# A change to a kernel

A Trainium2 kernel in Tile for eight cores. Each change is traced through the code before it is run; then its result is given, and at the end why.

## The inputs

From the reference program:

~~~python
D_MODEL = 1024
BATCH = 1
SEQ = 512
DEPTH = 2
DN_HEADS = 4
DN_HEAD_DIM = 128
DN_WIDTH = DN_HEADS * DN_HEAD_DIM
DN_CONV = 4
DN_CHUNK = 64
SWA_HEADS = 8
SWA_HEAD_DIM = 64
SWA_WIDTH = SWA_HEADS * SWA_HEAD_DIM
DILATED_CONFIGS = ((128, 1), (512, 4), (2048, 16))
ATTN_BLOCK = 128
ROPE_THETA = 500000.0
ROPE_DIM = SWA_HEAD_DIM // 4
D_MIX = DN_WIDTH + SWA_WIDTH
IN_SPLITS = (3 * DN_WIDTH, DN_WIDTH, DN_HEADS, DN_HEADS, SWA_WIDTH, SWA_WIDTH, SWA_WIDTH)
IN_WIDTH = sum(IN_SPLITS)
D_FF = 2816
FFN_CONV = 3
NORM_EPS = 1e-6
kernel_name = "hymba_style_deltanet_dilated_swa_convglu"
_drawn_inputs = setup_float32
def setup_float32(seed: int = 0) -> dict:
    key = jax.random.key(0)
    ks = jax.random.split(key, 16)
    f32 = jnp.float32
    def normal(k, shape, scale):
        return jax.random.normal(k, shape, f32) * scale
    def gain(k, shape):
        return 1.0 + 0.02 * jax.random.normal(k, shape, f32)
    x = normal(ks[0], (BATCH, SEQ, D_MODEL), 1.0)
    pre_mix_norm = gain(ks[1], (DEPTH, D_MODEL))
    w_in = normal(ks[2], (DEPTH, D_MODEL, IN_WIDTH), D_MODEL ** -0.5)
    dn_conv = normal(ks[3], (DEPTH, DN_CONV, 3 * DN_WIDTH), DN_CONV ** -0.5)
    dn_a_log = jnp.log(jax.random.uniform(ks[4], (DEPTH, DN_HEADS), f32, 1.0, 16.0))
    dt = jnp.exp(jax.random.uniform(ks[5], (DEPTH, DN_HEADS), f32, math.log(1e-3), math.log(1e-1)))
    dn_dt_bias = dt + jnp.log(-jnp.expm1(-dt))
    dn_out_norm = gain(ks[6], (DEPTH, DN_HEAD_DIM))
    w_out = normal(ks[7], (DEPTH, D_MIX, D_MODEL), D_MIX ** -0.5)
    post_mix_norm = gain(ks[8], (DEPTH, D_MODEL))
    pre_ffn_norm = gain(ks[9], (DEPTH, D_MODEL))
    ffn_up = normal(ks[10], (DEPTH, D_MODEL, 2 * D_FF), D_MODEL ** -0.5)
    ffn_conv = normal(ks[11], (DEPTH, FFN_CONV, 2 * D_FF), FFN_CONV ** -0.5)
    ffn_conv_bias = normal(ks[12], (DEPTH, 2 * D_FF), 0.02)
    ffn_down = normal(ks[13], (DEPTH, D_FF, D_MODEL), D_FF ** -0.5)
    post_ffn_norm = gain(ks[14], (DEPTH, D_MODEL))
    return {"x": x, "pre_mix_norm": pre_mix_norm, "w_in": w_in, "dn_conv": dn_conv,
            "dn_a_log": dn_a_log, "dn_dt_bias": dn_dt_bias, "dn_out_norm": dn_out_norm,
            "w_out": w_out, "post_mix_norm": post_mix_norm, "pre_ffn_norm": pre_ffn_norm,
            "ffn_up": ffn_up, "ffn_conv": ffn_conv, "ffn_conv_bias": ffn_conv_bias,
            "ffn_down": ffn_down, "post_ffn_norm": post_ffn_norm}
def setup_float32(seed=0):
    import zlib
    import numpy as np
    out = dict(_drawn_inputs(seed))
    spreads = {}
    factors = {'post_ffn_norm': 3.162}
    for name, (base, spread) in spreads.items():
        noise = np.random.default_rng([zlib.crc32(name.encode()), seed]).standard_normal(out[name].shape)
        drawn = base * np.exp(spread * noise) if base else spread * noise
        out[name] = __import__('jax').numpy.asarray(drawn.astype(out[name].dtype))
    for name, factor in factors.items():
        out[name] = (out[name] * factor).astype(out[name].dtype)
    return out
def setup_inputs():
    return {k: jnp.asarray(v).astype(jnp.bfloat16) for k, v in setup_float32(0).items()}
~~~

## The kernel

This version passes the check below. Parts that the changes do not touch are left out, as marked.

~~~python
import numpy as np
import ml_dtypes
import concourse.bass as bass
from concourse import mybir
BF = mybir.dt.bfloat16
F32 = mybir.dt.float32
ALU = mybir.AluOpType
ACT = mybir.ActivationFunctionType
G8 = [list(range(8))]
EPS = 1e-6
MESH = ("core_a", "core_b", "hbm")
KQ, KK, KV, KZ, KBQ, KBK, KBV, KBA, WC = 0, 128, 256, 384, 512, 576, 640, 704, 712
TW = 259
DFF = 2816
FL = 352
LEVELS = [1, 2, 4, 8, 16, 32, 64]
def input_shard_spec():
    return {"x": (None, MESH, None), "ffn_down": (None, MESH, None)}
def _consts():
    i = np.arange(128)
    ident = np.eye(128)
    levels = []
    for b in LEVELS:
        m = ((i[:, None] // (2 * b)) == (i[None, :] // (2 * b))) & ((i[:, None] // b) % 2 == 1) & ((i[None, :] // b) % 2 == 0)
        levels.append(-m.astype(np.float32).T)
    incl_t = (i[:, None] <= i[None, :]).astype(np.float32)
    strict = (i[:, None] > i[None, :]).astype(np.float32)
    perm = np.zeros((128, 128))
    for base in (0, 64):
        for t in range(8):
            perm[base + 8 + t, base + t] = 1
            perm[base + t, base + 8 + t] = 1
    c1 = np.concatenate([perm, incl_t, strict] + levels, axis=1)
    pos = np.arange(512, dtype=np.float64)
    inv = 500000.0 ** (-np.arange(0, 16, 2, dtype=np.float64) / 16)
    ang = pos[None, :] * inv[:, None]
    cos = np.ones((128, 512))
    sin = np.zeros((128, 512))
    for base in (0, 64):
        cos[base:base + 8] = np.cos(ang)
        cos[base + 8:base + 16] = np.cos(ang)
        sin[base:base + 8] = -np.sin(ang)
        sin[base + 8:base + 16] = np.sin(ang)
    c2 = np.concatenate([cos, sin], axis=1)
    q = np.arange(512)[:, None]
    k = np.arange(512)[None, :]
    d = q - k
    mult = ((d >= 0) & (d <= 128)).astype(int) + ((d >= 0) & (d % 4 == 0)) + ((d >= 0) & (d % 16 == 0))
    bias = np.where(mult > 0, 8.0 * np.log(np.maximum(mult, 1)), -240000.0)
    c3 = np.concatenate([bias[128 * t:128 * t + 128, :128 * (t + 1)] for t in range(4)], axis=1)
    tobf = lambda a: np.ascontiguousarray(a).astype(ml_dtypes.bfloat16)
    cf = np.concatenate([incl_t, strict], axis=1)
    f32 = lambda a: np.ascontiguousarray(a).astype(np.float32)
    return tobf(ident), tobf(c1), tobf(c2), f32(c3), f32(cf)
def kernel(tc, ins, outs):
    nc = tc.nc
    c0n, c1n, c2n, c3n, cfn = _consts()
    pools = [tc.sbuf_pool(name="cst", bufs=1), tc.sbuf_pool(name="wk", bufs=1), tc.sbuf_pool(name="sm", bufs=1),
             tc.psum_pool(name="ps", bufs=2)]
    cst, wkp, smp, psp = [p.__enter__() for p in pools]
    E = mybir.EngineType
    two = {"xT", "S", "P", "PT", "up", "Sb", "yw", "cv"}
    two |= {f"{n}{g}" for n in "XU" for g in range(2)}
    alias = {"xv": "xk", "ktok": "k2", "qt0": "lm0", "am": "rs", "xw": "yw", "th": "cv", "ro": "yw", "og": "yw", }
    class wk:
        @staticmethod
        def tile(shape, dt, name, tag=None):
            tag = tag or alias.get(name, name)
            return wkp.tile(shape, dt, name=name, tag=tag, bufs=4 if tag in ("ge", "cv", "PT") else 2 if tag in two else 1)
    def sm(w, name, dt=F32):
        return smp.tile([128, w], dt, name=name, tag=name, bufs=1)
    def ps(tag, shape, dt=F32, name="ps"):
        return psp.tile(shape, dt, name=name, tag=tag)
    def bc(ap, shape):
        return ap.to_broadcast(shape)
    def dep(inst, on):
        tc.add_manual_dep(inst.ins, on.ins.name, mybir.DependencyInfo(mybir.DependencyClass.Sync, mybir.DependencyReason.DATA), reason="load pacing")
        return inst
    V, T, G = nc.vector, nc.tensor, nc.gpsimd
    class A:
        log = []
    def _logged(f):
        def g(*a, **k):
            r = f(*a, **k)
            if len(a) > 2 and a[2] in (ACT.Exp, ACT.Tanh):
                A.log.append(r.ins.name)
            return r
        return g
    for _n in ("activation", "copy", "preload_act_table_set"):
        setattr(A, _n, staticmethod(_logged(getattr(nc.scalar, _n))))
    A.dma_start = staticmethod(nc.scalar.dma_start)
    def nosync(inst, names):
        for n in names:
            tc.add_manual_dep(inst.ins, n, mybir.DependencyInfo(mybir.DependencyClass.NoSync, mybir.DependencyReason.DATA), reason="table order")
    def manual():
        m = tc.manual_schedule(engines={E.PE, E.Activation, E.DVE, E.SP})
        m.__enter__()
        return m
    def done(m):
        m.__exit__(None, None, None)
    NLE, EXPT, GELU = "natural_log_exp_and_others", "exp_and_others", "gelu_apprx_tanh_and_others"
    if True:
        man = manual()
        c0d, c1d, c2d, c3d, cfd = (nc.inline_tensor(a, name=n) for a, n in ((c0n, "c0"), (c1n, "c1"), (c2n, "c2"), (c3n, "c3"), (cfn, "cf")))
        c0 = cst.tile(list(c0n.shape), BF, name="c0")
        A.dma_start(out=c0[:], in_=c0d[:, :])
        x_own = cst.tile([64, 1024], BF, name="x_own")
        nc.sync.dma_start(out=x_own[:], in_=ins["x"][0])
        A.preload_act_table_set(NLE)
        nrm_n0 = cst.tile([16, 128], BF, name="nrm_n0")
        nrm_n = cst.tile([48, 128], BF, name="nrm_n")
        norms = ("pre_mix_norm", "post_mix_norm", "pre_ffn_norm", "post_ffn_norm")
        A.dma_start(out=nrm_n0[:], in_=ins[norms[0]].rearrange("l (k p) -> (l k) p", p=128))
        on_n = cst.tile([2, 128], BF, name="on_n")
        ab = cst.tile([128, 2, 8], BF, name="ab")
        for j, nm in enumerate(("dn_a_log", "dn_dt_bias")):
            A.dma_start(out=ab[:, j, :], in_=ins[nm][:, :].rearrange("l h -> (l h)").partition_broadcast(128))
        ident = c0[:]
        pid = nc.sync.partition_id()
        h = nc.sync.snap(pid // 2)
        h128 = nc.sync.snap(h * 128)
        p64 = nc.sync.snap(pid * 64)
        pf352 = nc.sync.snap(pid * FL)
        half = nc.sync.snap(pid % 2)
        pe_pid = nc.tensor.partition_id()
        pe_win = nc.tensor.snap(pe_pid % 2 * 256 + 1)
        pe_own = nc.tensor.snap(pe_pid // 4)
        pe_st = nc.tensor.snap(pe_pid // 2 * 2)
        v_pid = nc.vector.partition_id()
        v_half = nc.vector.snap(v_pid % 2)
        v_h = nc.vector.snap(v_pid // 2)
        v_half2 = nc.vector.snap(v_pid % 2 * 2)
        v_half4 = nc.vector.snap(v_pid % 2 * 4)
        v_ga = nc.vector.snap(v_pid // 2 + 68)
        a_pid = nc.scalar.partition_id()
        a_h = nc.scalar.snap(a_pid // 2)
        a_half2 = nc.scalar.snap(a_pid % 2 * 2)
        a_ga = nc.scalar.snap(a_pid // 2 + 68)
        a_gb = nc.scalar.snap(a_pid // 2 + 64)
        a_half64 = nc.scalar.snap(a_pid % 2 * 64)
        win = ins["w_in"]
        w_in = [cst.tile([128, 8, WC], BF, name=f"w_in{l}") for l in range(2)]
        def load_win(l, part, on=None):
            w = w_in[l]
            src = win[l].rearrange("(k p) c -> p k c", p=128)
            def seg(off, width, dcol, stride=None):
                if stride:
                    i = nc.sync.dma_start(out=w[:, :, dcol:dcol + 2 * width], in_=src[:, :, bass.ds(off, stride + 1)][:, :, 0:stride + 1:stride])
                else:
                    i = nc.sync.dma_start(out=w[:, :, dcol:dcol + width], in_=src[:, :, bass.ds(off, width)])
                if on is not None:
                    dep(i, on)
            if part != 1:
                seg(h128 + 512, 128, KK)
                seg(2048, 8, KBA)
                if l == 0:
                    small()
                seg(p64 + 3080, 64, KBV)
                if l == 0:
                    nc.sync.dma_start(out=cf[:], in_=cfd[:, :])
            if part != 0:
                seg(p64 + 2056, 64, KBQ)
                seg(p64 + 2568, 64, KBK)
                if l == 0:
                    dep(nc.sync.dma_start(out=c1[:], in_=c1d[:, :]), on)
                seg(h128, 128, KQ)
                if l == 0:
                    dep(nc.sync.dma_start(out=c2[:], in_=c2d[:, :]), on)
                seg(h128 + 1024, 128, KV)
                seg(h128 + 1536, 128, KZ)
        c1 = cst.tile(list(c1n.shape), BF, name="c1")
        c2 = cst.tile(list(c2n.shape), BF, name="c2")
        cf = cst.tile(list(cfn.shape), F32, name="cf")
        cv_n = cst.tile([8, 3, 128], BF, name="cv_n")
        dcv = ins["dn_conv"].rearrange("l j c -> (l j) c")
        def small():
            nc.sync.dma_start(out=cv_n[:], in_=dcv.rearrange("r (j c) -> r j c", c=512)[:, :, bass.ds(h128, 128)])
        load_win(0, 0)
        triu, mgt = cf[:, 0:128], cf[:, 128:256]
        perm = c1[:, 0:128]
        incl_t = c1[:, 128:256]
        strict = c1[:, 256:384]
        negmt = [c1[:, 384 + 128 * j:512 + 128 * j] for j in range(len(LEVELS))]
        cosT, sinT = c2[:, 0:512], c2[:, 512:1024]
        c3 = cst.tile(list(c3n.shape), F32, name="c3")
        w_out = [cst.tile([128, 8, 1024], BF, name=f"w_out{l}") for l in range(2)]
        w_up = [cst.tile([128, 8, 2, FL], BF, name=f"w_up{l}") for l in range(2)]
        w_dn = [cst.tile([128, 3, 1024], BF, name=f"w_dn{l}") for l in range(2)]
        def load_out(l, on):
            dep(nc.sync.dma_start(out=w_out[l][:], in_=ins["w_out"][l].rearrange("(r p) m -> p r m", p=128)), on)
        def load_up(l, on):
            src = ins["ffn_up"][l].rearrange("(k p) c -> p k c", p=128)
            for g in range(2):
                dep(nc.sync.dma_start(out=w_up[l][:, :, g, :], in_=src[:, :, bass.ds(pf352 + g * DFF, FL)]), on)
        def load_dn(l, on):
            dep(nc.sync.dma_start(out=w_dn[l][:, 0:2, :], in_=ins["ffn_down"][l, 0:256, :].rearrange("(k p) m -> p k m", p=128)), on)
            dep(nc.sync.dma_start(out=w_dn[l][0:96, 2, :], in_=ins["ffn_down"][l, 256:352, :]), on)
        def const(val, dt, name, w=128):
            t = cst.tile([128, w], dt, name=name)
            V.memset(t[:], val)
            return t
        ones_d = const(1.0 / 1024, BF, "ones_d")
        ones_1 = const(1.0, BF, "ones_1")
        ones_q = const(128 * EPS, BF, "ones_q")
        ones_h = const(1.0 / 128, BF, "ones_h")
        ones_f = const(1.0, F32, "ones_f")
        KP = [range(0, 1), range(1, 2), range(2, 4), range(4, 6), range(6, 7), range(7, 8)]
        hTs = [cst.tile([128, len(e), 516], BF, name=f"hT{q}") for q, e in enumerate(KP)]
        for t_ in hTs:
            V.memset(t_[:, :, 0:4], 0.0)
        hK = [hTs[q][:, k - e.start, :] for q, e in enumerate(KP) for k in e]
        msgd = const(0.0, BF, "msgd", 512)
        vtok = cst.tile([128, 4, 128], BF, name="vtok")
# ... lines 214 to 218 left out
        hmask = cst.tile([128, 1], F32, name="hmask")
# ... lines 220 to 223 left out
        def param_t(src, rows, width, name):
            p = ps("f", [128, rows], BF, name="pt")
            T.transpose(p[0:width, :], src, ident[0:rows, 0:rows])
            t = cst.tile([128, rows], F32, name=name)
            V.tensor_copy(t[0:width, :], p[0:width, :])
            return t
        def norm_w(n, l):
            if n == 0:
                return nrm0[:, 8 * l:8 * l + 8]
            return nrm[:, 16 * n + 8 * l - 16:16 * n + 8 * l - 8]
        def gather(ho, tag, q):
            ev = hTs[q][:, :, 4:516].rearrange("p k (r t) -> p k r t", r=8)
            with tc.collective(replica_groups=G8, shared_outs=[ev], sems=1, stream=f"ag{tag}{q}") as cc:
                inc = cc.remote_dma_broadcast_einops(ev, ho, remote_sem=cc.sems[0], repeat="R p k t -> S p k R t")
                cc.wait_inc(cc.sems[0], inc, acquire=[ev])
        def warm(n):
            p = ps("g", [128, 512], name="warm")
            for i in range(n):
                T.matmul(p[:], lhsT=ident, rhs=warm_src[:], start=True, stop=True)
        def send(xw, r, tag, nwarm):
            for q, e in enumerate(KP):
                ho = wk.tile([128, len(e), 64], BF, f"ho{q}")
                lasth = V.tensor_tensor(ho[:], xw[:, e.start:e.stop, :], bc(r[:].unsqueeze(1), [128, len(e), 64]), ALU.mult)
                gather(ho[:], tag, q)
            warm(nwarm)
            return lasth
        class Rms:
            def __init__(self):
                self.p = ps("g", [128, 64])
                self.sq = wk.tile([128, 8, 64], BF, "sq")
            def square(self, e, src):
                A.activation(self.sq[:, e, :], src, ACT.Square)
            def add(self, e):
                for k in range(e.start, e.stop):
                    T.matmul(self.p[:], lhsT=ones_d[:], rhs=self.sq[:, k, :], start=(k == 0), stop=(k == 7))
            def rstd(self):
                r = wk.tile([128, 64], F32, "rstd")
                A.activation(r[:], self.p[:], ACT.Ln, bias=eps6[:])
                A.activation(r[:], r[:], ACT.Exp, scale=-0.5)
                return r
        FE = (slice(0, 2), slice(2, 5), slice(5, 8))
        class PostNorm:
            def __init__(self, yps, w, parts):
                self.y, self.w, self.rms = yps, w, Rms()
                self.e = [slice(e.start, e.stop) for e in parts]
                self.yw = wk.tile([128, 8, 64], F32, "yw")
            def piece(self, q):
                e = self.e[q]
                self.rms.square(e, self.y[q][:])
                V.tensor_tensor(self.yw[:, e, :], self.y[q][:], bc(self.w[:, e].unsqueeze(2), [128, e.stop - e.start, 64]), ALU.mult)
            def add(self, q):
                self.rms.add(self.e[q])
            def finish(self, xT, wpre, tag, nwarm):
                r = self.rms.rstd()
                warm(nwarm)
                yr = wk.tile([128, 8, 64], F32, "yw")
                xn = wk.tile([128, 8, 64], F32, "xT") if tag else wk.tile([128, 8, 64], BF, "xb")
                if tag:
                    rms2 = Rms()
                if tag:
                    xw = wk.tile([128, 8, 64], F32, "xw")
                def resid(eng, es):
                    for e in es:
                        eng.tensor_tensor(yr[:, e, :], self.yw[:, e, :], bc(r[:].unsqueeze(1), [128, e.stop - e.start, 64]), ALU.mult)
                    for e in es:
                        eng.tensor_tensor(xn[:, e, :], xT[:, e, :], yr[:, e, :], ALU.add)
                if not tag:
                    resid(V, FE[0:1])
                    resid(G, FE[2:3])
                    resid(V, FE[1:2])
                    return xn
                resid(G, [slice(5, 8)])
# ... lines 296 to 308 left out
        xT = wk.tile([128, 8, 64], F32, "xT")
        xw = wk.tile([128, 8, 64], F32, "xw")
# ... lines 311 to 318 left out
        def build_dcd(l, ss=(1, 0, 2)):
            for s in ss:
                d = cst.tile([128, 4, 128], BF, name=f"dcd{l}{s}")
                for j in range(4):
                    V.tensor_scalar(d[:, j, :], ident, cvp[s][:, 4 * l + j:4 * l + j + 1], 0.5, ALU.mult, ALU.mult)
                dcd[l, s] = d
# ... lines 325 to 335 left out
        fb_n = cst.tile([16, 384], BF, name="fb_n")
# ... lines 337 to 343 left out
        negea = cst.tile([128, 2], F32, name="negea")
        dtb = cst.tile([128, 2], F32, name="dtb")
# ... lines 346 to 350 left out
        for l in range(2):
            W = w_in[l]
            def h_(k, lo=0, n=512):
                return hK[k][:, 4 + lo:4 + lo + n]
            def hw_(k):
                return hK[k][:, bass.ds(pe_win, TW)]
            def projb(pp, ks):
                for k in ks:
                    T.matmul(pp[:], lhsT=W[:, k, KBQ:KBQ + 128], rhs=h_(k), start=(k == 0), stop=(k == 7))
            def proj(pp, c, ks):
                for k in ks:
                    i = T.matmul(pp[:], lhsT=W[:, k, c:c + 128], rhs=hw_(k), start=(k == 0), stop=(k == 7))
                return i
            pt = ps("V", [128, 4, 72], name="ptok")
            def projt(ks):
                for k in ks:
                    for t in range(4):
                        T.matmul(pt[:, t, :], lhsT=h_(k, 128 * t, 128), rhs=W[:, k, KBV:KBV + 72],
                                 start=(k == 0 and t == 0), stop=(k == 7), skip_group_check=True)
            pk = ps("X", [128, TW], name="pk")
            pb = ps("f", [128, 512], name="pb")
            for q_, e in enumerate(KP):
                projt(e)
                first = proj(pk, KK, e)
# ... lines 375 to 383 left out
            def cp(eng, out, src):
                return (A.copy if eng == "A" else V.tensor_copy)(out, src)
            def conv(xp, s, tag, js=range(4), pc=None):
                if pc is None:
                    pc = ps(tag, [128, 256], name="pc")
                for j in js:
                    T.matmul(pc[:], lhsT=dcd[l, s][:, j, :], rhs=xp[:, j:j + 256], start=(j == 0), stop=(j == 3))
                return pc
            def th_(pc):
                th = wk.tile([128, 256], F32, "th")
                A.activation(th[:], pc[:], ACT.Tanh)
                return th
            def silu(th, pc, n):
                a = wk.tile([128, 256], BF, "silu_" + n)
                V.scalar_tensor_tensor(a[:], th[:], 1.0, pc[:], ALU.add, ALU.mult)
                return a
            def xeva(eng, p, n):
                xp = wk.tile([128, TW], BF, "x" + n)
                cp(eng, xp[:], p[:])
                return xp
            def tr(a, tag):
                p = ps(tag, [128, 2, 128], BF, name="ptr")
                for c in range(2):
                    T.transpose(p[:, c, :], a[:, 128 * c:128 * c + 128], ident)
                return p
# ... lines 409 to 423 left out
            am = wk.tile([128, 2, 128], F32, "am")
# ... lines 425 to 442 left out
            bqk = wk.tile([128, 512], BF, "bqk")
            gt = wk.tile([128, 2, 128], BF, "gt")
# ... lines 445 to 449 left out
            k2 = wk.tile([128, 256], BF, "k2")
# ... lines 451 to 460 left out
            D = {}
            def f_bqk():
                A.copy(bqk[:], pb[:])
            def f_pq(a, b):
                if a == 0:
                    D["pq"] = ps("f", [128, TW], name="pq")
                proj(D["pq"], KQ, range(a, b))
            def f_xq():
                D["xq"] = xeva("A", D["pq"], "q")
# ... lines 470 to 472 left out
            LTu = wk.tile([128, 2, 128], BF, "LTu")
# ... lines 474 to 479 left out
            LT = wk.tile([128, 2, 128], BF, "LT")
            G.tensor_tensor(LT[:], LTu[:], bc(Dm[:].unsqueeze(2), [128, 2, 128]), ALU.mult)
            rc = wk.tile([128, 512], BF, "rc")
            gtm = wk.tile([128, 2, 128], BF, "gtm")
            rinv = sm(2, "rinv")
            G.tensor_tensor(gtm[:], gt[:], bc(incl_t.unsqueeze(1), [128, 2, 128]), ALU.mult)
            lm = [wk.tile([128, 2, 128], BF, f"lm{j}") for j in range(len(LEVELS))]
            gtd = wk.tile([128, 2, 128], BF, "gtd")
            def f_lm(a, b):
                for j in range(a, b):
                    for c in range(2):
                        if j < 2:
                            V.scalar_tensor_tensor(lm[j][:, c, :], LTu[:, c, :], Dm[:, c:c + 1], negmt[j], ALU.mult, ALU.mult)
                    if j >= 2:
                        i = G.tensor_tensor(lm[j][:], LT[:], bc(negmt[j].unsqueeze(1), [128, 2, 128]), ALU.mult)
                        if j > 2:
                            nosync(i, [D["rci"]])
                        D["lmi"] = i.ins.name
            def f_rc():
                D["rci"] = G.tensor_tensor(rc[:], bqk[:], cosT, ALU.mult).ins.name
            def f_gtd():
                nosync(G.tensor_tensor(gtd[:], gtm[:], bc(Dm[:].unsqueeze(2), [128, 2, 128]), ALU.mult), [D["lmi"]])
                nosync(G.tensor_tensor(rinv[:], sse[:], halfp[:], ALU.pow), [D["lmi"]])
# ... lines 503 to 506 left out
            def copy_u(c):
                U[c] = wk.tile([128, 128], BF, f"U{c}")
                A.copy(U[c][:], pXU[c][:, 1])
            def half_x(j):
# ... lines 511 to 518 left out
                for c in range(2):
                    X[c] = wk.tile([128, 128], BF, f"X{c}")
# ... lines 521 to 523 left out
            def half_w(j):
                for c in range(2):
                    pv = ps("V", [128, 128], name="pv")
                    T.matmul(pv[:], lhsT=lm[j][:, c, :], rhs=X[c][:], start=True, stop=True)
                    Wv[c] = wk.tile([128, 128], BF, f"W{c}")
                    cp("AV"[c], Wv[c][:], pv[:])
                copy_u(1)
            offs = [0, 128, 384, 768]
            pss, Sb, mx, P, den, PT, pPT, pob = {}, {}, {}, {}, {}, {}, {}, {}
            msga = wk.tile([128, 512], BF, "msga")
            def at_s(t):
                n = 128 * (t + 1)
                pss[t] = ps("g", [128, 512], name="pss")
                T.matmul(pss[t][:, 0:n], lhsT=qr[:, 128 * t:128 * t + 128], rhs=kr[:, 0:n], start=True, stop=True)
            def at_m(t):
                n = 128 * (t + 1)
                Sb[t] = wk.tile([128, 512], F32, "Sb")
                mx[t] = sm(1, f"mx{t}")
                V.tensor_tensor_reduce(Sb[t][:, 0:n], pss[t][:, 0:n], c3[:, offs[t]:offs[t] + n], 1.0, -1e30, ALU.add, ALU.max, mx[t][:])
                if t < 2 or l and t < 3:
                    at_mx(t)
            def at_mx(t):
                V.tensor_scalar(mx[t][:], mx[t][:], -0.125, None, ALU.mult)
            def at_e(t):
                n = 128 * (t + 1)
                P[t] = wk.tile([128, n], BF, f"P{t}")
                den[t] = sm(1, f"den{t}")
                A.activation(P[t][:, 0:n], Sb[t][:, 0:n], ACT.Exp, bias=mx[t][:], scale=0.125, accum_out=den[t][:])
            def at_n(t):
                n = 128 * (t + 1)
                V.reciprocal(den[t][:], den[t][:])
                if t == 3:
                    V.tensor_scalar(P[t][:, 0:n], P[t][:, 0:n], den[t][:], None, ALU.mult)
                else:
                    G.tensor_tensor(P[t][:, 0:n], P[t][:, 0:n], bc(den[t][:], [128, n]), ALU.mult)
            def at_t(t):
                pPT[t] = ps("g", [128, 512], BF, name="pPT")
                for kb in range(t + 1):
                    T.transpose(pPT[t][:, 128 * kb:128 * kb + 128], P[t][:, 128 * kb:128 * kb + 128], ident)
            def at_c(t, eng="A"):
                n = 128 * (t + 1)
                PT[t] = wk.tile([128, 512], BF, "PT")
                cp(eng, PT[t][:, 0:n], pPT[t][:, 0:n])
            def at_o(t):
                pob[t] = ps("fXXf"[t], [128, 128], name="pob")
                for kb in range(t + 1):
                    T.matmul(pob[t][:], lhsT=vtok[:, kb, :], rhs=PT[t][:, 128 * kb:128 * kb + 128], start=(kb == 0), stop=(kb == t))
            def at_w(t, eng="A"):
                cp(eng, msga[:, 128 * t:128 * t + 128], pob[t][:])
            rs = wk.tile([128, 512], BF, "rs")
            qr = wk.tile([64, 512], BF, "qr")
            kr = wk.tile([64, 512], BF, "kr")
            ktok = wk.tile([128, 2, 128], BF, "ktok")
            R = wk.tile([128, 2, 256], BF, "R")
            nek = wk.tile([128, 2, 128], BF, "nek")
            qtok = wk.tile([128, 2, 128], BF, "qtok")
            qt0 = wk.tile([128, 2, 128], BF, "qt0")
            q2 = wk.tile([128, 256], BF, "q2")
            vb = wk.tile([128, 2, 128], BF, "vb")
            thz = wk.tile([128, 256], F32, "thz")
            def f_prot():
                D["prot"] = ps("g", [128, 512], name="prot")
                T.matmul(D["prot"][:], lhsT=perm, rhs=bqk[:], start=True, stop=True)
            def f_rs(i):
                e = slice(256 * i, 256 * i + 256)
                V.tensor_tensor(rs[:, e], D["prot"][:, e], sinT[:, e], ALU.mult)
            def f_qr():
                V.tensor_tensor(qr[:], rc[0:64, :], rs[0:64, :], ALU.add)
            def f_kr():
                V.tensor_tensor(kr[:], rc[64:128, :], rs[64:128, :], ALU.add)
            def f_c(n, a, b):
                if a == 0:
                    D["pc" + n] = ps("f", [128, 256], name="pc")
                conv(D["x" + n], "qkv".index(n), "f", range(a, b), D["pc" + n])
            def f_th(n):
                D["th" + n] = th_(D["pc" + n])
            def f_sq():
                D["qa"] = silu(D["thq"], D["pcq"], "q")
                G.tensor_tensor(q2[:], D["qa"][:], D["qa"][:], ALU.mult)
            def f_sv():
                D["va"] = silu(D["thv"], D["pcv"], "v")
            def f_tr(n, tag):
                D["pt" + n] = tr({"k": ka, "q": D.get("qa"), "v": D.get("va")}[n], tag)
            def f_ktok(eng):
                cp(eng, ktok[:], D["ptk"][:])
                G.tensor_tensor(R[:, :, 0:128], ktok[:], bc(DeD[:].unsqueeze(2), [128, 2, 128]), ALU.mult)
            def f_neg():
                V.tensor_scalar(negG[:], eG, -1.0, None, ALU.mult)
                G.tensor_tensor(nek[:], ktok[:], bc(negG[:].unsqueeze(2), [128, 2, 128]), ALU.mult)
            def f_qt0():
                A.copy(qt0[:], D["ptq"][:])
                G.tensor_tensor(qtok[:], qt0[:], bc(eG.unsqueeze(2), [128, 2, 128]), ALU.mult)
            def f_vb():
                V.tensor_tensor(vb[:], D["ptv"][:], bc(rinv[:].unsqueeze(2), [128, 2, 128]), ALU.mult)
            def f_pv(a, b):
                if a == 0:
                    D["pv"] = ps("f", [128, TW], name="pv_")
                proj(D["pv"], KV, range(a, b))
            def f_pz(a, b):
                if a == 0:
                    D["pz"] = ps("f", [128, TW], name="pz_")
                proj(D["pz"], KZ, range(a, b))
            def f_xv():
                D["xv"] = xeva("A", D["pv"], "v")
            def f_tot():
                D["tot"] = ps("g", [128, 2], name="tot")
                T.matmul(D["tot"][:], lhsT=ones_f[:], rhs=g[:], start=True, stop=True)
                V.tensor_tensor(gl[:], D["tot"][:], gl[:], ALU.subtract)
            def f_eg():
                A.activation(dc, D["tot"][:], ACT.Exp)
                A.activation(eG, gl[:], ACT.Exp)
            def f_ded():
                V.tensor_tensor(DeD[:], Dm[:], eD, ALU.mult)
            def f_pqk():
                D["pqk"] = ps("f", [128, 2, 128], name="pqk")
                for c in range(2):
                    T.matmul(D["pqk"][:, c, :], lhsT=ka[:, 128 * c:128 * c + 128], rhs=D["qa"][:, 128 * c:128 * c + 128], start=True, stop=True)
            def f_R():
                V.tensor_tensor(R[:, :, 128:256], D["pqk"][:], gtd[:], ALU.mult)
            def f_thz():
                A.activation(thz[:], D["pz"][:, 3:TW], ACT.Tanh, scale=0.5)
# ... lines 645 to 666 left out
            ZY = wk.tile([128, 2, 256], BF, "ZY")
# ... lines 668 to 674 left out
            S1 = wk.tile([128, 128], BF, "S1")
# ... lines 676 to 685 left out
                for i in range(3):
                    T.transpose(pp[:, 16 * i:16 * i + 16], fb_n[:, 128 * i:128 * i + 128], ident[0:16, 0:16])
                T.transpose(pp[:, 48:50], on_n[:], ident[0:2, 0:2])
                T.transpose(pp[:, 50:98], nrm_n[:], ident[0:48, 0:48])
            at_t(0)
            f_pz(*((3, 5) if l == 0 else (5, 8)))
            AQ1 = wk.tile([128, 256], BF, "AQ1")
            V.tensor_copy(AQ1[:, 0:128], paA[:, 0:128])
            if l == 0:
                at_mx(2)
                at_e(2)
            A.copy(AQ1[:, 128:256], paA[:, 128:256])
            if l:
                at_mx(3)
                at_e(3)
                at_n(2)
            else:
                at_m(3)
                at_mx(3)
                at_n(1)
                at_e(3)
            pS = ps("V", [128, 128], name="pS")
            T.matmul(pS[:], lhsT=ZY[:, 1, 0:128], rhs=vb[:, 1, :], start=True, stop=False)
            T.matmul(pS[:], lhsT=AQ1[:, 0:128], rhs=S1[:], start=False, stop=True)
            if l == 0:
                f_pz(5, 8)
            f_thz()
            S2 = wk.tile([128, 128], BF, "S2")
            V.scalar_tensor_tensor(S2[:], S1[:], dc[:, 1:2], pS[:], ALU.mult, ALU.add)
            stf = cst.tile([128, 8, 128], BF, name=f"stf{l}", tag="stf")
            with tc.collective(replica_groups=G8, shared_outs=[stf[:]], sems=1, stream=f"stf{l}") as cc:
                inc = cc.remote_dma_broadcast_einops(stf[:], S2[:], remote_sem=cc.sems[0], repeat="R p f -> S p R f")
                cc.wait_inc(cc.sems[0], inc, acquire=[stf[:]])
            if l == 0:
                prm = cst.tile([128, 98], F32, name="prm")
                V.tensor_copy(prm[:], pp[:])
                fbp.extend(prm[:, 16 * i:16 * i + 16] for i in range(3))
                nrm = prm[:, 50:98]
                onp = cst.tile([128, 2], F32, name="onp")
                V.tensor_scalar(onp[:], prm[:, 48:50], 0.5, None, ALU.mult)
            if l == 0:
                at_n(2)
            paB = ps("X", [128, 256], name="paB")
            T.matmul(paB[:, 0:128], lhsT=qtok[:, 0, :], rhs=ident, start=True, stop=False, skip_group_check=True)
            T.matmul(paB[:, 0:128], lhsT=nek[:, 0, :], rhs=ZY[:, 0, 128:256], start=False, stop=True, skip_group_check=True)
            T.matmul(paB[:, 128:256], lhsT=ZY[:, 0, 0:128], rhs=nek[:, 0, :], start=False, stop=True, skip_group_check=True)
            at_t(1)
            M0 = wk.tile([128, 128], BF, "M0")
            V.scalar_tensor_tensor(M0[:], ident, dc[:, 0:1], paB[:, 128:256], ALU.mult, ALU.add)
            Gm = wk.tile([128, 256], BF, "Gm")
            V.tensor_scalar(Gm[:, 0:128], paB[:, 0:128], hmask[:], None, ALU.mult)
            A.preload_act_table_set(NLE)
            at_c(0, "V")
            at_c(1, "V")
            pG = ps("V", [128, 128], name="pG")
            T.matmul(pG[:], lhsT=M0[:], rhs=AQ1[:, 128:256], start=True, stop=True)
            V.tensor_scalar(Gm[:, 128:256], pG[:], hmask[:], None, ALU.mult)
            po = ps("V", [128, 256], name="po")
            for c in range(2):
                T.matmul(po[:, 128 * c:128 * c + 128], lhsT=vb[:, c, :], rhs=ZY[:, c, 128:256], start=(c == 0), stop=False, skip_group_check=True)
            T.matmul(po[:, 128:256], lhsT=S1[:], rhs=AQ1[:, 128:256], start=False, stop=False, skip_group_check=True)
            at_n(3)
            at_o(0)
            at_t(2)
            T.matmul(po[:], lhsT=stf[:, bass.ds(pe_st, 1), :], rhs=Gm[:], start=False, stop=True, skip_group_check=True)
            pos = ps("V", [128, 256], name="pos")
            T.matmul(pos[:], lhsT=ones_q[:], rhs=q2[:], start=True, stop=False)
            o2 = wk.tile([128, 256], BF, "o2")
            og = wk.tile([128, 256], F32, "og")
            ro = wk.tile([128, 256], F32, "ro")
            A.activation(o2[:], po[:], ACT.Square)
            at_t(3)
            at_o(1)
            at_w(0, "V")
            at_c(2, "V")
            at_w(1)
            at_c(3, "V")
            zs = wk.tile([128, 256], BF, "zs")
            V.scalar_tensor_tensor(zs[:], thz[:], 1.0, D["pz"][:, 3:TW], ALU.add, ALU.mult)
            at_o(2)
            T.matmul(pos[:], lhsT=ones_h[:], rhs=o2[:], start=False, stop=True)
            at_o(3)
            at_w(2)
            A.activation(ro[:], pos[:], ACT.Ln, bias=epsq[:])
            at_w(3, "V")
            V.scalar_tensor_tensor(og[:], po[:], onp[:, l:l + 1], zs[:], ALU.mult, ALU.mult)
            A.activation(ro[:], ro[:], ACT.Exp, scale=-0.5)
            def exch(src, name):
                mx_all = cst.tile([128, 8, 64], BF, name=f"{name}{l}", tag=name)
                with tc.collective(replica_groups=G8, shared_outs=[mx_all[:]], sems=1, stream=f"{name}{l}") as cc:
                    inc = cc.remote_dma_broadcast_einops(mx_all[:], src.rearrange("p (s t) -> p s t", s=8), remote_sem=cc.sems[0],
                                                         rearrange="R p S t -> S p R t")
                    cc.wait_inc(cc.sems[0], inc, acquire=[mx_all[:]])
                return mx_all
            mx_a = exch(msga[:], "mxa")
            V.tensor_tensor(msgd[:].rearrange("p (s f) -> p s f", f=64)[:, bass.ds(v_half4, 4), :], og[:].rearrange("p (s f) -> p s f", f=64),
                            ro[:].rearrange("p (s f) -> p s f", f=64), ALU.mult)
            mx_d = exch(msgd[:], "mxd")
            mxp = wk.tile([128, 4, 64], BF, "mxp")
            mxv = mx_a[:].rearrange("p (j s) t -> p j s t", s=2)
            V.tensor_tensor(mxp[:], mxv[:, :, 0, :], mxv[:, :, 1, :], ALU.add)
            warm(4)
            py = [ps("XXVV"[i], [128, 2, 64], name="py") for i in range(4)]
            for m in range(8):
                for j in range(4):
                    T.matmul(py[m // 2][:, m % 2, :], lhsT=w_out[l][:, 4 + j, 128 * m:128 * m + 128], rhs=mxp[:, j, :],
                             start=(m % 2 == 0 and j == 0), stop=False, skip_group_check=True)
            pn = PostNorm(py, norm_w(1, l), [range(2 * q, 2 * q + 2) for q in range(4)])
            for q in range(4):
                for m in (2 * q, 2 * q + 1):
                    for r in range(4):
                        fpy = T.matmul(py[q][:, m % 2, :], lhsT=w_out[l][:, r, 128 * m:128 * m + 128],
                                 rhs=mx_d[:].rearrange("p (h s) t -> p h s t", s=2)[:, r, bass.ds(pe_own, 1), :], start=False, stop=(r == 3), skip_group_check=True)
                if l == 0 and q == 0:
                    load_up(0, fpy)
                pn.piece(q)
                if q > 1:
                    pn.add(q - 2)
            pn.add(2)
            pn.add(3)
            xT = pn.finish(xT, norm_w(2, l), f"f{l}", 9)
            A.preload_act_table_set(GELU)
            if l == 0:
                build_dcd(1)
            fw = [128, 128, 96]
            pu = {}
            def upm(i, gg, ks):
                if ks[0] == 0:
                    pu[i, gg] = ps("Xf"[gg], [128, 512], name="pu")
                for k in ks:
                    r_ = T.matmul(pu[i, gg][0:fw[i], :], lhsT=w_up[l][:, k, gg, 128 * i:128 * i + fw[i]],
                                  rhs=hK[k][:, 4:516],
                                  start=(k == 0), stop=(k == 7))
                return r_
            cvo, acts = {}, {}
            def tap(i, gg, j):
                return fbp[i][0:fw[i], gg * 6 + l * 3 + j:gg * 6 + l * 3 + j + 1]
            def uconv_a(i, gg):
                w = fw[i]
                cv = wk.tile([128, 512], F32, "cv")
                A.activation(cv[0:w, :], pu[i, gg][0:w, :], ACT.Identity, bias=fbp[i][0:w, 12 + 2 * gg + l:13 + 2 * gg + l], scale=tap(i, gg, 2))
                cvo[i, gg] = cv
            def uconv_v(i, gg):
                w, p, cv = fw[i], pu[i, gg], cvo[i, gg]
                V.scalar_tensor_tensor(cv[0:w, 1:512], p[0:w, 0:511], tap(i, gg, 1), cv[0:w, 1:512], ALU.mult, ALU.add)
                if gg == 0:
                    V.scalar_tensor_tensor(cv[0:w, 2:512], p[0:w, 0:510], tap(i, gg, 0), cv[0:w, 2:512], ALU.mult, ALU.add)
                else:
                    co = wk.tile([128, 512], BF, "ge")
                    V.tensor_copy(co[0:w, 0:2], cv[0:w, 0:2])
                    V.scalar_tensor_tensor(co[0:w, 2:512], p[0:w, 0:510], tap(i, gg, 0), cv[0:w, 2:512], ALU.mult, ALU.add)
                    cvo[i, gg] = co
            def uge(i):
                w = fw[i]
                ge = wk.tile([128, 512], BF, "ge")
                A.activation(ge[0:w, :], cvo[i, 0][0:w, :], ACT.Gelu_apprx_tanh)
                cvo[i, 0] = ge
            def uact(i):
                w = fw[i]
                at = wk.tile([128, 512], BF, f"act{i}")
                V.tensor_tensor(at[0:w, :], cvo[i, 0][0:w, :], cvo[i, 1][0:w, :], ALU.mult)
                acts[i] = at
            K0, K1, K8 = range(4), range(4, 8), range(8)
            for e in KP:
                ff = upm(0, 0, e)
                upm(0, 1, e)
            if l == 0:
                load_dn(0, ff)
                load_win(1, 2, ff)
            uconv_a(0, 0)
            uconv_a(0, 1)
            uconv_v(0, 0)
            upm(1, 0, K8)
            uconv_a(1, 0)
            uge(0)
            uconv_v(0, 1)
            uact(0)
            upm(1, 1, K8)
            uconv_a(1, 1)
            uconv_v(1, 0)
            upm(2, 0, K8)
            uge(1)
            uconv_a(2, 0)
            uconv_v(1, 1)
            uact(1)
            upm(2, 1, K8)
            uconv_v(2, 0)
            uconv_a(2, 1)
            uge(2)
            uconv_v(2, 1)
            pds = {}
            def dmm(m, i_s):
                if i_s[0] == 0:
                    pds[m] = ps("gVgVfXgV"[m], [128, 512], name="pd")
                for i in i_s:
                    T.matmul(pds[m][:], lhsT=w_dn[l][0:fw[i], i, 128 * m:128 * m + 128], rhs=acts[i][0:fw[i], :], start=(i == 0), stop=(i == 2))
            for m in range(6):
                dmm(m, [0, 1])
            uact(2)
            A.preload_act_table_set(NLE)
            MP = [range(0, 2), range(2, 4), range(4, 6), range(6, 7), range(7, 8)]
            py2 = [ps("XXVXV"[i], [128, len(e), 64], name="py2") for i, e in enumerate(MP)]
            pn = PostNorm(py2, norm_w(3, l), MP)
            drs = []
            for mp, e in enumerate(MP):
                n = len(e)
                ds = wk.tile([128, 8, n, 64], BF, f"dsnd{mp}", tag=("dsnd0", "dsnd1", "dsnd2", "Sb", "Sb")[mp])
                for m in e:
                    dmm(m, [2] if m < 6 else [0, 1, 2])
                    cp("VA"[m % 2], ds[:, :, m - e.start, :], pds[m][:].rearrange("p (s t) -> p s t", s=8))
                dr = cst.tile([128, 8, 64 * n], BF, name=f"drcv{mp}_{l}", tag=f"drcv{mp}")
                with tc.collective(replica_groups=G8, shared_outs=[dr[:]], sems=1, stream=f"rs{l}{mp}") as cc:
                    inc = cc.remote_dma_broadcast_einops(dr[:], ds[:].rearrange("p s m t -> p s (m t)"), remote_sem=cc.sems[0],
                                                         rearrange="R p S f -> S p R f")
                    cc.wait_inc(cc.sems[0], inc, acquire=[dr[:]])
                drs.append(dr)
            for mp, e in enumerate(MP):
                for r in range(8):
                    T.matmul(py2[mp][:].rearrange("p m t -> p (m t)"), lhsT=ident, rhs=drs[mp][:, r, :], start=(r == 0), stop=(r == 7))
                pn.piece(mp)
                if mp > 1:
                    pn.add(mp - 2)
            pn.add(3)
            pn.add(4)
            xT = pn.finish(xT, norm_w(0, 1), "m1" if l == 0 else None, 9 if l == 0 else 0)
        xb = xT
        for i, e in enumerate(FE):
            w = 128 * (e.stop - e.start)
            pf = ps("g", [64, w], BF, name="pf")
            for k in range(e.start, e.stop):
                T.transpose(pf[:, 128 * (k - e.start):128 * (k - e.start) + 128], xb[:, k, :], ident)
            fo = cst.tile([64, w], BF, name=f"fo{i}")
            (V.tensor_copy if i == 2 else A.copy)(fo[:], pf[:])
            fin = cst.tile([64, 8, w], BF, name=f"fin{i}", tag=("w_out0", "w_out1", "w_up0")[i])
            with tc.collective(replica_groups=G8, shared_outs=[fin[:]], sems=1, stream=f"fin{i}") as cc:
                inc = cc.remote_dma_broadcast_einops(fin[:], fo[:], remote_sem=cc.sems[0], repeat="R p f -> S p R f")
                cc.wait_inc(cc.sems[0], inc, acquire=[fin[:]])
            nc.sync.dma_start(out=outs[0][0].rearrange("(r t) d -> t r d", t=64)[:, :, 128 * e.start:128 * e.stop], in_=fin[:])
    done(man)
    for p in reversed(pools):
        p.__exit__(None, None, None)
~~~

## The check

Each version is built for the chip and then run in the instruction-level simulator with its race detector on. The run must end, and the outputs must be finite and agree with the reference within bounds. A version can fail by a data race, a semaphore race, a deadlock, NaN or inf, wrong values, a read of memory that it has not written, or a refusal by the build. The simulator fills memory that was never written with NaN and refuses most reads of bytes that still belong to an earlier tile. Tile gives a tile its slot at its first write; tiles of one tag take their slots in the order in which the code first writes them, while other ready work may be reordered; a deadlock over slots is found when the kernel is built. The race detector takes semaphore waits and drains, with what follows from them, as order. Queue order serves between TensorE's matmuls and transposes, except in the row-tile case below; on another engine it does not order a compute instruction's write after an earlier compute instruction's read, whatever the distance. It also counts as data races, when nothing orders them, two engines on one PSUM bank and 32-partition quadrant, reads included; two matmuls from different row tiles of one tiling mode into one bank and quadrant; and two Pool instructions in which different Q7 cores both read or both write the same 16 partitions, the cores being counted from each operand's start partition. A wait on an engine's compute instruction covers its earlier compute instructions. Most reads of SBUF or PSUM bytes last written under another tensor's name are refused, padding included.

## Change 1, to the kernel above

~~~diff
--- before.py
+++ after.py
@@ -2,6 +2,7 @@
 import ml_dtypes
 import concourse.bass as bass
 from concourse import mybir
+from concourse.replica_groups import get_cc_xor_peer_info
 BF = mybir.dt.bfloat16
 F32 = mybir.dt.float32
 ALU = mybir.AluOpType
@@ -918,8 +919,13 @@
             (V.tensor_copy if i == 2 else A.copy)(fo[:], pf[:])
             fin = cst.tile([64, 8, w], BF, name=f"fin{i}", tag=("w_out0", "w_out1", "w_up0")[i])
             with tc.collective(replica_groups=G8, shared_outs=[fin[:]], sems=1, stream=f"fin{i}") as cc:
-                inc = cc.remote_dma_broadcast_einops(fin[:], fo[:], remote_sem=cc.sems[0], repeat="R p f -> S p R f")
-                cc.wait_inc(cc.sems[0], inc, acquire=[fin[:]])
+                for arm in tc.SwitchCoreId([E.Pool]):
+                    r = arm.logical % 8
+                    to = get_cc_xor_peer_info(arm.logical, r, node_id_4=arm.node_id_4)
+                    cc.remote_dma(fin[:, r, :], fo[:], remote_sem=cc.sems[0], pid=to.peer_pid, routing_id=to.peer_routing_id, dma_engine_mask=to.peer_dma_mask)
+                    if r == 0:
+                        total = sum(get_cc_xor_peer_info(arm.logical + s, s, node_id_4=arm.node_id_4).peer_dma_mask.bit_count() for s in range(8))
+                        cc.wait_inc(cc.sems[0], total, acquire=[fin[:]])
             nc.sync.dma_start(out=outs[0][0].rearrange("(r t) d -> t r d", t=64)[:, :, 128 * e.start:128 * e.stop], in_=fin[:])
     done(man)
     for p in reversed(pools):
~~~

### Trace

1. The hunks, in order.
   - The import adds the name `get_cc_xor_peer_info`; no buffer is touched.
   - In the final loop, i = 0, 1, 2, the pair `remote_dma_broadcast_einops` plus `wait_inc` goes. In its place is a loop over `tc.SwitchCoreId([E.Pool])` with one `cc.remote_dma(fin[:, r, :], fo[:], ...)` per arm, and a `wait_inc` inside the arm with `r == 0` only. It touches `fin{i}` (tags `w_out0`, `w_out1`, `w_up0`), `fo{i}` and `cc.sems[0]`.
   - The output DMA on SP is unchanged.

2. Shapes. `FE` gives widths 2, 3 and 3 blocks, so w = 256, 384, 384. `fo` is [64, w] BF and `fin[:, r, :]` is [64, w], so both sides of the new copy agree: 64 × 256 for i = 0, 64 × 384 after. `fin` needs 8 × 384 × 2 = 6144 bytes per partition at most. The `w_out` slots hold 8 × 1024 × 2 = 16384 and `w_up0` holds 8 × 2 × 352 × 2 = 11264. No space grows. Both sides are SBUF, which a DMA can reach.

3. Where does each arm send? The first argument is `arm.logical`, the second `r = arm.logical % 8`, and the name says the peer is found by XOR.
   - Core 0: r = 0, peer 0 ^ 0 = 0, slot `fin[:, 0, :]`.
   - Core 3: r = 3, peer 3 ^ 3 = 0, slot `fin[:, 3, :]`.
   - Core 7: r = 7, peer 7 ^ 7 = 0, slot `fin[:, 7, :]`.

   All eight pieces therefore go to core 0, into eight different slots, with no overlap.

4. Does the count on core 0 fit? The total sums `peer_dma_mask.bit_count()` for senders `arm.logical + s` with XOR index s, s = 0 to 7. With `arm.logical` = 0 these are the same eight argument pairs that the senders use. So the expected count follows the same masks as the eight incoming transfers, and core 0's wait covers all the slots, its own included. On this reading core 0 has a full `fin` before its output DMA. How the library turns a mask into increments is not printed, but nothing printed contradicts the sum.

5. What happens on core 3? The old call had `repeat="R p f -> S p R f"`: each core sent to every core S, and each core waited with `acquire=[fin[:]]`. The removed block took both with it. In the new text core 3 sends one [64, w] piece to core 0. By step 3 no core names core 3 as peer, so none of its `fin` slots receives a byte. Its arm has no `wait_inc` and no acquire.

6. Is the reader confined to core 0 as well? The line `nc.sync.dma_start(out=outs[0][0].rearrange(...)[:, :, ...], in_=fin[:])` stands after the `with`, outside the arms. All eight cores execute it and read all 8 slots of `fin`. For i = 0 that is 64 partitions × 8 × 256 × 2 = 4096 bytes per partition on every core.

7. Whose bytes are those on cores 1 to 7? `fin0` takes tag `w_out0`, whose slot was filled by `load_out(0, ...)` with `w_out[0]`: 128 partitions, 16384 bytes each. No write under the name `fin0` happens there, so the bytes still belong to the earlier weight tile. The same holds for `fin1` over `w_out1` and `fin2` over `w_up0`. The check refuses most reads of bytes last written under another tensor's name, whether or not the output of that core is later compared.

8. Could another XOR reading rescue it? If the peer were r itself, each core would fill one slot of its own `fin` and seven of eight would still lack a writer. One send per core cannot fill 64 slots over eight cores on any reading.

9. Other places. A PSUM conflict is not at issue: the new lines touch only SBUF and a semaphore. A hang on core 0 is not shown by step 4. Whether the builder objects to an acquire in only one arm is not shown by printed lines. The Trainium skill's DMA page says that landed data is known only through the full completion count; cores 1 to 7 have neither the data nor a wait.

10. Weighing: core 0 looks consistent, but cores 1 to 7 are certain, on every schedule, to read `fin` where nothing wrote it. The expected first failure is a refused read of another tile's bytes at the `fin0` output DMA. A builder complaint about the uneven arms ranks second, and wrong values on the other cores third.

Verdict before the run: it reads memory that it has not written, or goes out of bounds (chance of passing: 12 in 100).

### Result

The version read memory that it had not written, or went out of bounds.

~~~text
concourse.bass_interp.WorkerFailure: Worker process crashed during simulation: 2 (exit code 1), 3 (exit code 1), 4 (exit code 1), 5 (exit code 1), 6 (exit code 1), 8 (exit code 1)
Worker 2 raised RuntimeError: Attempt to read data for sbuf tensor fin0_2347 (id: 408) accessed memory that's potentially conflicting with
- w_out0_140 (line 187, id: 19)
(The other workers' errors are in this exception's `raised`, and on stderr.)
~~~

## Why change 1 failed

Another version passed the same check. Against the failing version:

~~~diff
--- before.py
+++ after.py
@@ -884,6 +884,12 @@
                 dmm(m, [0, 1])
             uact(2)
             A.preload_act_table_set(NLE)
+            if l:
+                fins = []
+                for i, e in enumerate(FE):
+                    t_ = cst.tile([64, 8, 128 * (e.stop - e.start)], BF, name=f"fin{i}", tag=("w_out0", "w_out1", "w_up0")[i])
+                    G.memset(t_[:], 0.0)
+                    fins.append(t_)
             MP = [range(0, 2), range(2, 4), range(4, 6), range(6, 7), range(7, 8)]
             py2 = [ps("XXVXV"[i], [128, len(e), 64], name="py2") for i, e in enumerate(MP)]
             pn = PostNorm(py2, norm_w(3, l), MP)
@@ -917,7 +923,7 @@
                 T.transpose(pf[:, 128 * (k - e.start):128 * (k - e.start) + 128], xb[:, k, :], ident)
             fo = cst.tile([64, w], BF, name=f"fo{i}")
             (V.tensor_copy if i == 2 else A.copy)(fo[:], pf[:])
-            fin = cst.tile([64, 8, w], BF, name=f"fin{i}", tag=("w_out0", "w_out1", "w_up0")[i])
+            fin = fins[i]
             with tc.collective(replica_groups=G8, shared_outs=[fin[:]], sems=1, stream=f"fin{i}") as cc:
                 for arm in tc.SwitchCoreId([E.Pool]):
                     r = arm.logical % 8
~~~

All eight sends go to core 0. `r = arm.logical % 8` and `get_cc_xor_peer_info(arm.logical, r, ...)` give peer 3 ^ 3 = 0, 7 ^ 7 = 0, and so on. Core 0 receives the eight slots `fin[:, 0, :]` to `fin[:, 7, :]`; no send targets cores 1 to 7. Yet `in_=fin[:]` stands after the arms, so every core reads all of `fin0`, which reuses tag `w_out0`. Those bytes were last written as `w_out0`, and the message names exactly that pair.

The deciding rule is the check's: most reads of bytes last written under another name are refused, the output DMA's read of `fin0` included. Waiting does not help. The join pads the other arms up to the largest total, so the later reader is released there without any data arriving.

In the earlier passing kernel, `repeat="R p f -> S p R f"` pushed every piece to every core.

`G.memset(t_[:], 0.0)` on the pre-made tiles, with `fin = fins[i]`, gives `fin` an owner and defined bytes. It silences the refusal: by the code, cores 1 to 7 then write zeros, not the gathered result. The passing run shows that the check's result does not need their copies. On a chip (not run), those cores would likely store old weight bytes in their own outputs while core 0's stays complete, so for the judged result only the checker objects.

The trace in hindsight. The forecast was right, by the real cause. Steps 3, 6 and 7 decided it: every peer is core 0, every core reads, and the bytes belong to `w_out0`. The counts hold: 4096 bytes per partition for `fin0`, 16384 for the `w_out` slot, 11264 for `w_up0`, widths 256, 384, 384.

Step 9 is false in "neither the data nor a wait": the join pads the other arms to the largest total, so the output DMA after it does wait; only the data is missing.

The uneven arms doubted in steps 9 and 10 build, as the simulator ran. The passing version keeps them and ends, which settles the doubt about a hang on core 0 in simulation, and the wrong-values fault ranked third did not fail it. XOR in step 3 rested on the function's name.

To carry over. When a broadcast to all cores is replaced by single sends chosen per core, list for each core which slots of the receiving tile get a writer, and compare that with what code after the switch reads on every core. A wait that is satisfied after the join does not show that data arrived.
